# A change to a kernel

A Trainium2 kernel in Tile. Each change is traced through the code before it is run; then its result is given, and at the end why.

## The inputs

From the reference program:

~~~python
D_MODEL = 1024
BATCH = 1
SEQ = 512
DEPTH = 2
HEAD_DIM = 64
N_SB_HEADS = 4
N_MOBA_HEADS = 4
N_MLA_HEADS = 4
N_NSA_HEADS = 4
N_MEM_HEADS = 4
MEM_LEN = 256
BRANCH_W = 4 * HEAD_DIM
N_BRANCHES = 5
Q_BLOCK = 128
MOBA_BLOCK = 256
MOBA_TOPK = 3
MLA_Q_RANK = 256
MLA_KV_RANK = 128
MLA_NOPE = 64
MLA_ROPE = 32
MLA_V = 64
ROPE_THETA = 10000.0
NSA_CMP_LEN = 32
NSA_CMP_STRIDE = 16
NSA_SEL_LEN = 64
NSA_TOPN = 16
NSA_WINDOW = 512
NSA_PHI_HIDDEN = 128
N_GROUPS = 4
EXPERTS_PER_GROUP = 4
N_EXPERTS = N_GROUPS * EXPERTS_PER_GROUP
D_EXPERT = 256
TOPK_IN_GROUP = 2
DEEPNORM_ALPHA = (2.0 * DEPTH) ** 0.25
DEEPNORM_BETA = (8.0 * DEPTH) ** -0.25
LN_EPS = 1e-5
RMS_EPS = 1e-6
NEG = -1e30
BIG = 1e30
IN_TOTAL = sum(IN_SIZES)
IN_SPLITS = tuple(int(c) for c in np.cumsum(IN_SIZES)[:-1])
kernel_name = 'hybrid_gated_sparse_mixers_hmoe'
~~~

The reference program's inputs, by name, type and shape:

~~~text
x: float32 [1, 512, 1024]
mem: float32 [1, 256, 1024]
w_in: float32 [2, 1024, 2860]
g_cq: float32 [2, 256]
g_ckv: float32 [2, 128]
w_uq: float32 [2, 256, 384]
w_ukv: float32 [2, 128, 512]
nsa_pe: float32 [2, 32, 64]
w_phi_k1: float32 [2, 2048, 128]
w_phi_k2: float32 [2, 128, 64]
w_phi_v1: float32 [2, 2048, 128]
w_phi_v2: float32 [2, 128, 64]
w_mem_kv: float32 [2, 1024, 512]
w_br: float32 [2, 5, 256, 1024]
w_gate: float32 [2, 5, 1024, 1024]
b_gate: float32 [2, 5, 1024]
w_out: float32 [2, 1024, 1024]
ln1_g: float32 [2, 1024]
ln1_b: float32 [2, 1024]
w_rg: float32 [2, 1024, 4]
b_rg: float32 [2, 4]
w_re: float32 [2, 4, 1024, 4]
b_re: float32 [2, 4, 4]
w_up: float32 [2, 16, 1024, 512]
w_down: float32 [2, 16, 256, 1024]
ln2_g: float32 [2, 1024]
ln2_b: float32 [2, 1024]
~~~

## The kernel

This version passes the check below. Parts that the changes do not touch are left out, as marked.

~~~python
import math
from contextlib import ExitStack
import numpy as np
import concourse.bass as bass
import concourse.tile as tile
from concourse import mybir
F32 = mybir.dt.float32
F32R = mybir.dt.float32r
BF16 = mybir.dt.bfloat16
I32 = mybir.dt.int32
U32 = mybir.dt.uint32
AF = mybir.ActivationFunctionType
ALU = mybir.AluOpType
AX = mybir.AxisListType
P = 128
D = 1024
S = 512
NT = 4
KT = 8
DEPTH = 2
MEM = 256
ALPHA = (2.0 * DEPTH) ** 0.25
LN_EPS = 1e-5
RMS_EPS = 1e-6
NCMP = 31
BIGN = 1e33
CAP = 128
NE = 16
DE = 256
SLOPES = [2.0 ** (-2.0 * (h + 1)) for h in range(4)]
# ... lines 31 to 42 left out
    half = 16
# ... lines 44 to 61 left out
class Trunk:
    def __init__(self, tc, A, C, out, dbg=None, upto=None):
        self.tc, self.nc, self.A, self.C, self.out = tc, tc.nc, A, C, out
        self.dbg, self.upto = dbg or {}, upto
        self.uid = 0
    def nm(self, s):
        self.uid += 1
        return f"{s}_{self.uid}"
    def dump(self, name, ap):
        if name in self.dbg:
            self.nc.sync.dma_start(self.dbg[name], ap)
    def sb(self, pool, shape, tag, dt=F32):
        return pool.tile(shape, dt, tag=tag, name=self.nm(tag))
    def ps(self, tag, shape=(P, 512)):
        return self.pp[tag].tile(list(shape), F32, tag=tag, name=self.nm(tag))
    def hi(self, out, in_, scale=None, eng="act"):
        nc = self.nc
        if eng == "act":
            if scale is None:
                nc.scalar.copy(out, in_)
            elif isinstance(scale, float):
                nc.scalar.activation(out, in_, AF.Copy, scale=scale)
            else:
                nc.scalar.activation(out, in_, AF.Copy, scale=scale)
        else:
            if scale is None:
                nc.vector.tensor_copy(out, in_)
            else:
                nc.vector.tensor_scalar(out, in_, scale, None, ALU.mult)
    def lo(self, out, in_, hi, scale=None, eng="dve"):
        nc = self.nc
        e = nc.vector if eng == "dve" else nc.gpsimd
        if scale is None:
            e.tensor_tensor(out, in_, hi.bitcast(F32), ALU.subtract)
        else:
            e.scalar_tensor_tensor(out, in_, scale, hi.bitcast(F32), ALU.mult, ALU.subtract)
    def mm(self, out, lhsT, rhs, start, stop):
        self.nc.tensor.matmul(out, lhsT, rhs, start=start, stop=stop)
    def mm3(self, out, ah, al, bh, bl, start, stop):
        self.mm(out, ah, bh, start, False)
        self.mm(out, ah, bl, False, False)
        self.mm(out, al, bh, False, stop)
    def tr(self, out, in_, k=P):
        self.nc.tensor.transpose(out, in_, self.ident[:k, :k])
    def load_w(self, src, shape, tag="rw", pool=None):
        t = self.sb(pool or self.wp, [P, 1024 if tag == "rw" else 256], tag)
        n = 1
        for x in shape:
            n *= x
        v = t[:, :n]
        if len(shape) == 2:
            v = v.rearrange("p (a b) -> p a b", a=shape[0])
        if src is not None:
            self.nc.sync.dma_start(v, src)
        return v
    def split_w(self, raw, tag="wh", eng="dve", pool=None):
        a, b = raw.shape[1:]
        n = a * b if tag == "bh" else 1024
        t = self.sb(pool or self.wp, [P, 2, n], tag, F32R)
        h, l = (t[:, i, : a * b].rearrange("p (a b) -> p a b", a=a) for i in range(2))
        self.hi(h, raw)
        self.lo(l, raw, h, eng=eng)
        return h, l
    def cols(self, w, c0, n):
        return w[:, c0 : c0 + n].rearrange("(k p) c -> p k c", p=P)
    def fm_tile(self, wh, wl, M=P, N=S, x=None, cut=1):
        o = self.ps("f")
        xh, xl = (self.xh, self.xl) if x is None else x
        for c in range(cut):
            n = slice(c * N // cut, (c + 1) * N // cut)
            for k in range(KT):
                for m, (a, b) in enumerate(((wh, xh), (wh, xl), (wl, xh))):
                    self.nc.tensor.matmul(o[:M, n], a[:, k, :M], b[:, k, n], start=c + k + m == 0, stop=k == KT - 1 and m == 2,
                                          skip_group_check=cut > 1)
        return o
    def fm_chunk(self, w, c0, use, n=2, cut=1):
        for j in range(n):
            h, l = self.split_w(self.load_w(self.cols(w, c0 + j * P, P), (KT, P)))
            use(j, self.fm_tile(h, l, cut=cut))
    def tm_chunk(self, w, c0, use, x=None, nt=NT, outer="k"):
        xh, xl = (self.xh, self.xl) if x is None else x
        o = [self.ps("f") for _ in range(nt // 2)]
        hl = {}
        def part(g, kk, t):
            if g not in hl:
                hl[g] = self.split_w(self.load_w(w[512 * g : 512 * g + 512, c0 : c0 + 256].rearrange("(k p) c -> p k c", p=P), (4, 256)))
            h, l = hl[g]
            k = 4 * g + kk
            sl = slice(t * P, (t + 1) * P)
            d = o[t // 2][:, 256 * (t % 2) : 256 * (t % 2) + 256]
            for m, (a, b) in enumerate(((xh, h), (xh, l), (xl, h))):
                self.nc.tensor.matmul(d, a[:, k, sl], b[:, kk, :], start=k == 0 and m == 0 and t % 2 == 0,
                                      stop=k == KT - 1 and m == 2, skip_group_check=True)
# ... lines 155 to 160 left out
    def q_stack(self, ps, rows, scale):
        q = self.sb(self.ap, [P, S], "qk", F32R)
        other = self.H2[rows.start == 0]
        self.hi(q[rows, :], ps[rows, :S], scale)
        self.lo(q[other, :], ps[rows, :S], q[rows, :], scale)
        return q
    def k_pair(self, ps, n=S):
        kh = [self.sb(self.ap, [P, S], "qk", F32R) for _ in range(2)]
        kl = self.sb(self.ap, [P, S], "qk", F32R)
        for r, k in zip(self.H2, kh):
            other = self.H2[r.start == 0]
            self.hi(k[r, :n], ps[r, :n])
            self.hi(k[other, :n], ps[r, :n])
            self.lo(kl[r, :n], ps[r, :n], k[r, :n])
        return [(kh[0], kl, self.H2[0]), (kh[1], kl, self.H2[1])]
    def v_split(self, ps, nh=4):
        v = self.sb(self.ap, [P, nh, P], "v", F32R)
        src = ps[:, : nh * 64].rearrange("p (h d) -> p h d", d=64)
        self.hi(v[:, :, 0:64], src)
        self.lo(v[:, :, 64:128], src, v[:, :, 0:64])
        return v
    def score_block(self, i, L, passes, strip, slope=1.0, gate=None, causal=False):
        nc = self.nc
        s = self.ps("s")
        sl = slice(i * P, (i + 1) * P)
        n = len(passes)
        for j, (qq, kk) in enumerate(passes):
# ... lines 188 to 206 left out
    def to_pt(self, e, nb, dst):
        t = self.ps("pt")
        for b in range(nb):
            self.tr(t[:, b * P : (b + 1) * P], e[:, b * P : (b + 1) * P])
        src = t[:, : nb * P].rearrange("p (b q) -> p b q", q=P)
        h, l = dst
        self.hi(h, src)
        self.lo(l, src, h)
    def pv_out(self, pv, o32, at):
        tmp = self.sb(self.ap, [P, S], "ot")
        self.nc.scalar.copy(tmp[0:64, :], pv[64:128, :S])
        self.nc.vector.tensor_tensor(o32[at, :], pv[0:64, :S], tmp[0:64, :], ALU.add)
    def o_split(self, o32):
        o = self.sb(self.gp, [P, 2, S], "oh", F32R)
        h, l = o[:, 0, :], o[:, 1, :]
        self.hi(h, o32)
        self.lo(l, o32, h)
        return h, l
    def o_tile(self):
        return self.sb(self.gp, [P, S], "oo")
    def pt_tiles(self):
        h = self.sb(self.ap, [P, 13 * P], "pth", F32R)
        l = self.sb(self.ap, [P, 13 * P], "ptl", F32R)
        return h, l
    def causal_dst(self, pt, i, rev=False):
        out = []
        for t in pt:
            v = t.rearrange("p (c q) -> p c q", q=P)
            a = v[:, i : i + 3 * i + 1 : 3, :]
            out.append(a)
        return out
    def causal_pv(self, pv, pt, vt, start, stop):
        for j in range(NT):
            n = S - P * j
            c0 = (j + 3 * j) * P
            for m, t in enumerate(pt):
                self.mm(pv[:, P * j : S], vt(j), t[:, c0 : c0 + n], start and j == 0 and m == 0, stop and j == NT - 1 and m == 1)
    def causal_head(self, passes, vt, strip=0, slope=1.0):
        pt = self.pt_tiles()
        for i in range(NT):
            L = P * (i + 1)
            e = self.score_block(i, L, passes, self.strip[:, 384 - P * i : 512] if strip == 0 else None, slope, causal=strip == 1)
            self.to_pt(e, i + 1, self.causal_dst(pt, i))
        pv = self.ps("pv")
        self.causal_pv(pv, pt, vt, True, True)
        return pv
    def std_passes(self, q, k, qr=None):
        kh, kl, r = k
        return [(lambda sl: q[:, sl], lambda sl: kh[:, sl]), (lambda sl: q[r, sl], lambda sl: kl[r, sl])]
    def mem_kv(self, l):
        A = self.A
# ... lines 258 to 280 left out
        def __init__(self, tiles):
            self.tiles = tiles
        def __getitem__(self, at):
            return self.tiles[at[1]][:, at[2]]
    def mem_q(self, l, cut=1):
        self.mq = []
        def use(j, ps):
            for r in self.H2:
                self.mq.append(self.q_stack(ps, r, -0.125))
        self.fm_chunk(self.A["w_in"][l], 2604, use, cut=cut)
        yield
# ... lines 292 to 309 left out
    def sb_v(self, l, outer="k"):
        self.sv = []
        self.tm_chunk(self.A["w_in"][l], 512, lambda t, ps: self.sv.append(self.v_split(ps)), outer=outer)
        yield
    def sb_qkv(self, l):
        w = self.A["w_in"][l]
        self.sq, self.sk = [], []
        def useq(j, ps):
            for r in self.H2:
                self.sq.append(self.q_stack(ps, r, 0.125))
        def usek(j, ps):
            self.sk += self.k_pair(ps)
        self.fm_chunk(w, 0, useq)
        yield
        self.fm_chunk(w, 256, usek)
        yield
    def sb_att(self, l, out):
        nc = self.nc
        for pr in range(2):
            o32 = self.o_tile()
            out.append(o32)
            for hh in range(2):
# ... lines 332 to 334 left out
                for i in range(NT):
                    L = P * (i + 1)
# ... lines 337 to 357 left out
        def useq(j, ps):
            for r in self.H2:
                self.bq.append(self.q_stack(ps, r, -0.125 / SLOPES[len(self.bq)]))
        def usek(j, ps):
            self.bk += self.k_pair(ps)
# ... lines 363 to 368 left out
    def moba_att(self, l, out):
        for pr in range(2):
            o32 = self.o_tile()
            out.append(o32)
            for hh in range(2):
                h = 2 * pr + hh
                q, k = self.bq[h], self.bk[h]
                pv = self.causal_head(self.std_passes(q, k), lambda j: self.bv[j][:, h, :], 0, SLOPES[h])
                self.pv_out(pv, o32, self.H2[hh])
                yield
            self.dump(f"o_moba{pr}_{l}", o32)
    def mla_qkv(self, l):
        nc, A = self.nc, self.A
        w = A["w_in"][l]
        SC = -(96.0 ** -0.5)
# ... lines 384 to 406 left out
        u = self.sb(self.wp, [P, 2, 1024], "wh", F32R)
# ... lines 408 to 432 left out
        yield
        def normed(c, js):
            rb = self.ps("s")
            for t in range(NT):
                self.tr(rb[:, t * P : (t + 1) * P], rk[:, c + 2 * t : c + 2 * t + 1].to_broadcast([P, P]))
            for j in js:
                x, g = cq[j], self.pcol[:, 40 + j : 41 + j]
                nc.vector.tensor_tensor(x, x, rb, ALU.mult)
                cc[j] = self.sb(self.ap, [P, 2, S], "cp", F32R)
                self.hi(cc[j][:, 0, :], x, g)
                self.lo(cc[j][:, 1, :], x, cc[j][:, 0, :], g)
# ... lines 444 to 499 left out
    def mla_att(self, l, out):
        for pr in range(2):
            o32 = self.o_tile()
            out.append(o32)
            for hh in range(2):
                h = 2 * pr + hh
                (qa, qb), (ka, kb) = self.lq[h], self.lk[h]
                K = slice(0, 96)
# ... lines 508 to 525 left out
        def tile_of(c0, c1):
            raw = self.load_w(None, (KT, P))
            nc.sync.dma_start(raw[:, :, 0:64], self.cols(w, 2208 + c0, 64))
            nc.sync.dma_start(raw[:, :, 64:128], self.cols(w, 2208 + c1, 64))
            return self.fm_tile(*self.split_w(raw))
# ... lines 531 to 581 left out
        kk = tile_of(128, 256)
# ... lines 583 to 602 left out
        def useq(j, ps):
            for r in self.H2:
                self.nq.append(self.q_stack(ps, r, -0.125 / SLOPES[len(self.nq)]))
# ... lines 606 to 684 left out
    def setup(self):
        nc, C = self.nc, self.C
        cp = self.cp
        def ld(name, shape, src=None, tag=None):
            t = cp.tile(shape, F32, tag=tag or name, name=tag or name)
            nc.scalar.dma_start(t, C[name] if src is None else src)
            return t
# ... lines 692 to 697 left out
        self.zeros = cp.tile([P, 1], F32, tag="zeros", name="zeros")
        nc.vector.memset(self.zeros, 0.0)
        self.ones = cp.tile([P, 2], F32, tag="ones", name="ones")
        nc.vector.memset(self.ones, 1.0)
        self.mhalf = cp.tile([P, 16], F32, tag="mhalf", name="mhalf")
# ... lines 703 to 705 left out
        self.trib = cp.tile([P, P], BF16, tag="trib", name="trib")
        nc.vector.tensor_copy(self.trib, tri)
        self.onesb = cp.tile([P, P], BF16, tag="onesb", name="onesb")
        nc.vector.memset(self.onesb, 1.0)
        self.gate = cp.tile([P, NT, 12], F32, tag="gate", name="gate")
# ... lines 711 to 718 left out
        ps = self.ps("f")
# ... lines 720 to 724 left out
    def x_tile(self, src, t):
        for g in range(2):
            x = self.ps("f")
            for j in range(4):
                self.tr(x[:, j * P : (j + 1) * P], src[:, (4 * g + j) * P : (4 * g + j + 1) * P])
            v = x.rearrange("p (k q) -> p k q", q=P)
            h = self.xh[:, 4 * g : 4 * g + 4, t * P : (t + 1) * P]
            self.hi(h, v)
            self.lo(self.xl[:, 4 * g : 4 * g + 4, t * P : (t + 1) * P], v, h)
    @staticmethod
    def weave(*parts):
        at = sorted(((j + 0.5 + 0.01 * i) / n, i) for i, (g, n) in enumerate(parts) for j in range(n))
        for _, i in at:
            next(parts[i][0], None)
        for g, _ in parts:
            for _ in g:
                pass
    def start(self, l):
        A = self.A
# ... lines 744 to 762 left out
    def mixer(self, l):
# ... lines 764 to 766 left out
        for n, (b, att, na) in enumerate(seq):
            outs.append((b, []))
            parts = [(att(l, outs[n][1]), na)]
            if n > 0:
                parts.append((self.gates(l, *outs[n - 1], n == 1), 8))
            if nxt[n] is not None:
                parts.append((nxt[n][0](l), nxt[n][1]))
            self.weave(*parts)
        return outs[-1]
    def new_x(self):
        self.xh = self.sb(self.base, [P, KT, S], "xh", F32R)
        self.xl = self.sb(self.base, [P, KT, S], "xl", F32R)
    def fill_rows(self, n, after):
        with self.tc.issue_after(after.ins):
            self.nc.gpsimd.dma_start(self.xd[n * CAP : (n + 1) * CAP, :].rearrange("p (a c) -> p a c", c=S),
                                     self.rope.unsqueeze(1).to_broadcast([P, 2, S]))
    def norm(self, x, s1, sq):
        nc = self.nc
        mv = self.sb(self.rp, [P, 4], "mv")
        nc.vector.tensor_scalar(mv[:, 0:1], s1, -1.0 / D, None, ALU.mult)
        nc.scalar.activation(sq, x, AF.Square, bias=mv[:, 0:1], accum_out=mv[:, 1:2])
        nc.vector.tensor_scalar(mv[:, 1:2], mv[:, 1:2], 1.0 / D, LN_EPS, ALU.mult, ALU.add)
        nc.gpsimd.tensor_tensor(mv[:, 2:3], mv[:, 1:2], self.mhalf[:, 0:1], ALU.pow)
        nc.vector.tensor_tensor(mv[:, 3:4], mv[:, 0:1], mv[:, 2:3], ALU.mult)
        return mv[:, 0:1], mv[:, 2:3], mv[:, 3:4]
    def affine(self, out, x, gb):
        self.nc.vector.tensor_tensor(out, x, gb[0], ALU.mult)
        self.nc.gpsimd.tensor_tensor(out, out, gb[1], ALU.add)
    def ln_params(self, which, l, pool, tag):
        t = self.sb(pool, [P, 2, D], tag)
        for j, n in enumerate(("g", "b")):
            self.nc.scalar.dma_start(t[:, j, :], self.A[f"ln{which}_{n}"][l].unsqueeze(0).to_broadcast([P, D]))
        return t[:, 0, :], t[:, 1, :]
    def w_out(self, l, h_dram):
        nc, A, tc = self.nc, self.A, self.tc
        mg = self.mg
        with tc.tile_pool(name=f"wo{l}", bufs=1, reuse_waits="tile") as wop:
            wop = self.bufs(wop)
            w = A["w_out"][l]
            wt = []
            for k in range(KT):
                own = k < self.nwh
                h, lw = self.split_w(self.load_w(w[k * P : (k + 1) * P, :], (1, D)), "wh" if own else "wo", pool=self.wp if own else wop)
                wt.append((h[:, 0, :], lw[:, 0, :]))
            self.router_w(l, wop)
            gb = self.ln_params(1, l, wop, "lnp")
            mh = self.sb(self.base, [P, KT, S], "xh", F32R)
            ml = self.sb(self.base, [P, KT, S], "xl", F32R)
            for f in range(KT):
                self.hi(mh[:, f, :], mg[:, f, :], 0.5)
                self.lo(ml[:, f, :], mg[:, f, :], mh[:, f, :], 0.5)
            self.h1 = self.sb(self.base, [P, NT, D], "mg")
            self.route_start()
            for t in range(NT):
                hr = self.sb(wop, [P, D], "hr")
                nc.scalar.dma_start(hr, h_dram[t * P : (t + 1) * P, :])
                sl = slice(t * P, (t + 1) * P)
                s = self.sb(self.rp, [P, 4], "s1")
                lp = self.ps("pt")
                for half in range(2):
                    c = slice(512 * half, 512 * half + 512)
                    o = self.ps("f")
                    for k in range(KT):
                        self.mm3(o, mh[:, k, sl], ml[:, k, sl], wt[k][0][:, c], wt[k][1][:, c], k == 0, k == KT - 1)
                    nc.vector.scalar_tensor_tensor(hr[:, c], hr[:, c], ALPHA, o, ALU.mult, ALU.add, accum_out=s[:, half : half + 1])
                    self.logits(lp, hr, half, wop)
                nc.vector.tensor_tensor(s[:, 2:3], s[:, 0:1], s[:, 1:2], ALU.add)
                nmu, r, shift = self.norm(hr, s[:, 2:3], self.h1[:, t, :])
                lg = self.lg[:, t, :]
                nc.vector.scalar_tensor_tensor(lg, self.rb[:, 1, :], nmu, lp[:, :20], ALU.mult, ALU.add)
                nc.vector.scalar_tensor_tensor(lg, lg, r, self.rb[:, 0, :], ALU.mult, ALU.add)
                nc.scalar.activation(hr, hr, AF.Identity, bias=shift, scale=r)
                self.affine(self.h1[:, t, :], hr, gb)
                self.route(t, lg)
    def router_w(self, l, pool):
        nc, A = self.nc, self.A
        raw = self.sb(pool, [P, KT, 20], "wr0")
        nc.scalar.dma_start(raw[:, :, 0:4], A["w_rg"][l].rearrange("(k p) g -> p k g", p=P))
        for g in range(4):
            nc.scalar.dma_start(raw[:, :, 4 + 4 * g : 8 + 4 * g], A["w_re"][l, g].rearrange("(k p) e -> p k e", p=P))
        rb = self.sb(pool, [P, 20], "rb0")
        nc.scalar.dma_start(rb[:, 0:4], A["b_rg"][l].unsqueeze(0).to_broadcast([P, 4]))
        nc.scalar.dma_start(rb[:, 4:20], A["b_re"][l].rearrange("g e -> (g e)").unsqueeze(0).to_broadcast([P, 16]))
        self.wr = self.sb(pool, [P, KT, 20], "wr")
        nc.vector.tensor_tensor(self.wr, raw, self.pcol[:, 43:51].unsqueeze(2).to_broadcast([P, KT, 20]), ALU.mult)
        o = self.ps("s")
        for k in range(KT):
            self.mm(o[:, :20], self.pcol[:, 51 + k : 52 + k].to_broadcast([P, P]), raw[:, k, :], k == 0, k == KT - 1)
        for k in range(KT):
            self.mm(o[:, 32:52], self.ones[:, 0:1].to_broadcast([P, P]), self.wr[:, k, :], k == 0, k == KT - 1)
        self.rb = self.sb(pool, [P, 2, 20], "rb")
        nc.vector.tensor_tensor(self.rb[:, 0, :], o[:, :20], rb, ALU.add)
        nc.vector.tensor_copy(self.rb[:, 1, :], o[:, 32:52])
    def logits(self, o, x, half, pool):
        xT = self.sb(pool, [P, 4, P], "h1T")
        ps = self.ps("s")
        for j in range(4):
            k = 4 * half + j
            self.tr(ps[:, j * P : (j + 1) * P], x[:, k * P : (k + 1) * P])
        self.nc.scalar.copy(xT, ps.rearrange("p (k q) -> p k q", q=P))
        for j in range(4):
            k = 4 * half + j
            self.mm(o[:, :20], xT[:, j, :], self.wr[:, k, :], k == 0, k == KT - 1)
    def route_start(self):
        rp = self.rp
        self.lg = self.sb(rp, [P, NT, 20], "lg")
        self.gm = self.sb(rp, [P, NT], "gm")
        self.ev = self.sb(rp, [P, NT, 2], "ev")
        self.M = self.sb(rp, [P, NT, 2, 16], "M")
        self.rank = self.sb(rp, [P, NT, 16], "rank")
        self.sidx = self.sb(rp, [P, NT, 2], "sidx", I32)
        self.cb = self.sb(rp, [P, NT + 1, 16], "cb", BF16)
        self.nc.vector.memset(self.cb[:, 0, :], 0.0)
        self.scat = []
    def first_max(self, v, mx, oh, name):
        V = self.nc.vector
        k = self.sb(self.rp, [P, 8], name)
        V.tensor_reduce(mx, v, AX.X, ALU.max)
        V.tensor_scalar(k[:, 0:4], v, mx, None, ALU.is_equal)
        V.tensor_tensor_reduce(k[:, 0:4], k[:, 0:4], self.vec[:, 1:5], 1.0, 0.0, ALU.mult, ALU.max, accum_out=k[:, 4:5])
        V.tensor_scalar(oh, k[:, 0:4], k[:, 4:5], None, ALU.is_equal)
    def route(self, t, lg):
        nc, rp = self.nc, self.rp
        V = nc.vector
        goh = self.sb(rp, [P, 4], "goh")
        self.first_max(lg[:, 0:4], self.gm[:, t : t + 1], goh, "gk")
        t4 = self.sb(rp, [P, 4, 4], "t4")
        V.tensor_tensor(t4, lg[:, 4:20].rearrange("p (g e) -> p e g", g=4), goh.unsqueeze(1).to_broadcast([P, 4, 4]), ALU.mult)
        el = self.sb(rp, [P, 4], "el")
        V.tensor_reduce(el, t4, AX.X, ALU.add)
# ... lines 897 to 900 left out
        M = self.M[:, t]
# ... lines 902 to 907 left out
        rk = self.ps("pt")
        self.mm(rk[:, :16], self.onesb, self.cb[:, t, :], True, False)
        self.mm(rk[:, :16], self.trib, mb, False, True)
        rank = self.rank[:, t, :]
        slot = self.sb(rp, [P, 16], "slot")
# ... lines 913 to 920 left out
        for c in range(2):
            i = nc.gpsimd.indirect_dma_start(
                out=self.xd[:, :], out_offset=bass.IndirectOffsetOnAxis(ap=self.sidx[:, t, c : c + 1], axis=0),
                in_=self.h1[:, t, :], in_offset=None, bounds_check=NE * CAP - 1, oob_is_err=False)
            for o in self.scat:
                self.tc.declare_no_dep(i.ins, o.ins, reason="rows of other tokens")
            self.scat.append(i)
    def route_rest(self):
        nc, rp = self.nc, self.rp
        V = nc.vector
        tot = self.ps("pt")
        self.mm(tot[:, :16], self.onesb, self.cb[:, NT, :], True, True)
        cnt = self.sb(rp, [P, 2], "cnt")
        V.tensor_reduce(cnt[:, 0:1], tot[:, :16], AX.X, ALU.max)
        self.cnt = self.sb(rp, [P, 1], "cnti", I32)
        V.tensor_copy(self.cnt, cnt[:, 0:1])
        tmp = self.sb(self.ep, [P, NT, 2, 16], "rbig")
        tm2 = self.sb(self.ep, [P, NT, 2, 16], "rbig")
        w = self.sb(rp, [P, 8, NT, 2], "rw")
        V.tensor_tensor(tmp, self.M, self.rank.unsqueeze(2).to_broadcast([P, NT, 2, 16]), ALU.mult)
        V.tensor_reduce(w[:, 0], tmp, AX.X, ALU.add)
        V.tensor_tensor(tm2, self.M.rearrange("p t c e -> p (t c) e"), self.vec[:, 8:24].unsqueeze(1).to_broadcast([P, NT * 2, 16]), ALU.mult)
        V.tensor_reduce(w[:, 1], tm2, AX.X, ALU.add)
        V.tensor_tensor(w[:, 2], w[:, 0], w[:, 1], ALU.subtract)
        V.tensor_scalar(w[:, 3], w[:, 2], float(self.cap), None, ALU.is_ge)
        V.tensor_scalar(w[:, 2], w[:, 2], float(self.cap - 1), None, ALU.min)
        V.tensor_tensor(w[:, 2], w[:, 2], w[:, 1], ALU.add)
        self.gidx = self.sb(rp, [P, NT, 2], "gidx", I32)
        V.tensor_copy(self.gidx, w[:, 2])
        eg = self.sb(rp, [P, NT, 4], "eg")
        V.tensor_tensor(eg, self.lg[:, :, 0:4], self.gm.unsqueeze(2).to_broadcast([P, NT, 4]), ALU.subtract)
        nc.scalar.activation(eg, eg, AF.Exp)
        V.tensor_reduce(w[:, 4, :, 0], eg, AX.X, ALU.add)
        e = w[:, 5]
        V.tensor_tensor(e, self.ev, self.ev[:, :, 0:1].to_broadcast([P, NT, 2]), ALU.subtract)
        nc.scalar.activation(e, e, AF.Exp)
        V.tensor_reduce(w[:, 4, :, 1], e, AX.X, ALU.add)
        V.tensor_tensor(w[:, 6, :, 0], w[:, 4, :, 0], w[:, 4, :, 1], ALU.mult)
        V.reciprocal(w[:, 6, :, 0], w[:, 6, :, 0])
        V.tensor_tensor(e, e, w[:, 6, :, 0:1].to_broadcast([P, NT, 2]), ALU.mult)
        wo = w[:, 7]
        V.tensor_tensor(wo, e, w[:, 3], ALU.mult)
        self.wc = self.sb(rp, [P, NT, 2], "wc")
        V.tensor_tensor(self.wc, e, wo, ALU.subtract)
        V.tensor_scalar(wo, wo, 1.0 / ALPHA, None, ALU.mult)
        V.tensor_tensor(tmp, self.M, wo.unsqueeze(3).to_broadcast([P, NT, 2, 16]), ALU.mult)
        self.ow = self.sb(rp, [P, NT, 16], "ow")
        V.tensor_tensor(self.ow, tmp[:, :, 0], tmp[:, :, 1], ALU.add)
    def swiglu(self, ps, pool):
        nc = self.nc
        t = self.sb(pool, [P, DE], "sw")
        nc.scalar.activation(t, ps[:, :DE], AF.Tanh, scale=0.5)
        nc.vector.scalar_tensor_tensor(t, t, 1.0, ps[:, :DE], ALU.add, ALU.mult)
        nc.vector.tensor_tensor(t, t, ps[:, DE : 2 * DE], ALU.mult)
        return t
    def past_capacity(self, l):
        nc, A = self.nc, self.A
        h1T = self.sb(self.base, [P, KT, S], "xh")
        for t in range(NT):
            for g in range(2):
                ps = self.ps("f")
                for j in range(4):
                    self.tr(ps[:, j * P : (j + 1) * P], self.h1[:, t, (4 * g + j) * P : (4 * g + j + 1) * P])
                nc.scalar.copy(h1T[:, 4 * g : 4 * g + 4, t * P : (t + 1) * P], ps.rearrange("p (k q) -> p k q", q=P))
        wt = self.sb(self.base, [P, 2, 2048], "xl")
        for e in range(NE):
            ups = [self.ps("s"), self.ps("s"), self.ps("pt"), self.ps("pt")]
            for half in range(2):
                wu = wt[:, half].rearrange("p (k f) -> p k f", k=4)
                nc.sync.dma_start(wu, A["w_up"][l, e, 512 * half : 512 * half + 512, :].rearrange("(k p) f -> p k f", p=P))
                for t in range(NT):
                    for k in range(4):
                        self.mm(ups[t], h1T[:, 4 * half + k, t * P : (t + 1) * P], wu[:, k, :], half + k == 0, half * k == 3)
            wd = wt[:, 0].rearrange("p (k f) -> p k f", k=2)
            nc.sync.dma_start(wd, A["w_down"][l, e].rearrange("(k p) f -> p k f", p=P))
            for t in range(NT):
                hh = self.swiglu(ups[t], self.ep)
                tp = self.ps("pv")
                for j in range(2):
                    self.tr(tp[:, j * P : (j + 1) * P], hh[:, j * P : (j + 1) * P])
                hT = self.sb(self.ep, [P, DE], "hTf")
                nc.vector.tensor_scalar(hT, tp[:, :DE], 0.5, None, ALU.mult)
                for half in range(2):
                    c = slice(512 * half, 512 * half + 512)
                    y = self.ps("f")
                    for j in range(2):
                        self.mm(y, hT[:, j * P : (j + 1) * P], wd[:, j, c], j == 0, j == 1)
                    nc.vector.scalar_tensor_tensor(self.h1[:, t, c], y, self.ow[:, t, e : e + 1], self.h1[:, t, c], ALU.mult, ALU.add)
    def expert_loads(self, l, e):
        nc, A = self.nc, self.A
        out = []
        for j in range(6):
            pool, tag = self.slots[self.nraw % len(self.slots)]
            self.nraw += 1
            t = self.sb(pool, [P, 1024], tag)
            if j < 4:
                v = t.rearrange("p (k f) -> p k f", k=2)
                nc.sync.dma_start(v, A["w_up"][l, e, 256 * j : 256 * j + 256, :].rearrange("(k p) f -> p k f", p=P))
            else:
                v = t.rearrange("p (k f) -> p k f", k=1)
                nc.sync.dma_start(v, A["w_down"][l, e, P * (j - 4) : P * (j - 3), :].rearrange("(k p) f -> p k f", p=P))
            out.append(v)
        return out
    def expert_split(self, raw, n):
        tag, pool = ("wh", self.wp) if self.nhi % (self.nwh + self.neh) < self.nwh else ("eh", self.ep)
        self.nhi += 1
        return self.split_w(raw, tag, "pool" if n in self.pool_lo else "dve", pool)
    def experts(self, l, pre):
        nc = self.nc
        xT = self.sb(self.base, [P, 2, 2, KT, P], "xh", F32R)
        yb = self.sb(self.base, [P, 4, D], "xl")
        for e in range(NE):
            raws = pre[e] if e in pre else self.expert_loads(l, e)
            xe = yb[:, 2 + e % 2, :]
            self.xq.dma_start(xe, self.xd[e * CAP : (e + 1) * CAP, :])
            xh, xl = xT[:, e % 2, 0], xT[:, e % 2, 1]
            for g in range(2):
                x = self.ps("s")
                for j in range(4):
                    k = 4 * g + j
                    self.tr(x[:, j * P : (j + 1) * P], xe[:, k * P : (k + 1) * P])
                v = x.rearrange("p (k q) -> p k q", q=P)
                self.hi(xh[:, 4 * g : 4 * g + 4, :], v)
                self.lo(xl[:, 4 * g : 4 * g + 4, :], v, xh[:, 4 * g : 4 * g + 4, :])
            up = self.ps("f")
            for j in range(4):
                h, lw = self.expert_split(raws[j], j)
                for kk in range(2):
                    k = 2 * j + kk
                    self.mm(up, xh[:, k, :], h[:, kk, :], k == 0, False)
                    self.mm(up, xh[:, k, :], lw[:, kk, :], False, False)
                    self.mm(up, xl[:, k, :], h[:, kk, :], False, k == KT - 1)
            hh = self.swiglu(up, self.ep)
            tp = self.ps("pv")
            for j in range(2):
                self.tr(tp[:, j * P : (j + 1) * P], hh[:, j * P : (j + 1) * P])
            hT = self.sb(self.ep, [P, 2, DE], "hT", F32R)
            self.hi(hT[:, 0, :], tp[:, :DE], 0.5)
            self.lo(hT[:, 1, :], tp[:, :DE], hT[:, 0, :], 0.5)
            y = [self.ps("pt"), self.ps("pt")]
            for j in range(2):
                h, lw = self.expert_split(raws[4 + j], 4 + j)
                js = slice(j * P, (j + 1) * P)
                for half in range(2):
                    c = slice(512 * half, 512 * half + 512)
                    self.mm(y[half], hT[:, 0, js], h[:, 0, c], j == 0, False)
                    self.mm(y[half], hT[:, 0, js], lw[:, 0, c], False, False)
                    self.mm(y[half], hT[:, 1, js], h[:, 0, c], False, j == 1)
            yo = yb[:, e % 2, :]
            nc.scalar.copy(yo[:, :512], y[0])
            nc.scalar.copy(yo[:, 512:], y[1])
            self.yq.dma_start(self.yd[e * CAP : (e + 1) * CAP, :], yo)
    def combine(self, l):
        nc = self.nc
        gb = self.ln_params(2, l, self.wp, "wh")
        for t in range(NT):
            ys = []
            for c in range(2):
                y = self.sb(self.ap, [P, D], ("pth", "ptl", "cp", "cp")[2 * (t % 2) + c])
                nc.gpsimd.indirect_dma_start(
                    out=y, out_offset=None, in_=self.yd[:, :],
                    in_offset=bass.IndirectOffsetOnAxis(ap=self.gidx[:, t, c : c + 1], axis=0),
                    bounds_check=NE * CAP - 1, oob_is_err=False)
                ys.append(y)
            h = self.h1[:, t, :]
            s = self.sb(self.rp, [P, 4], "s1")
            nc.vector.scalar_tensor_tensor(h, ys[0], self.wc[:, t, 0:1], h, ALU.mult, ALU.add)
            nc.vector.scalar_tensor_tensor(h, ys[1], self.wc[:, t, 1:2], h, ALU.mult, ALU.add, accum_out=s[:, 0:1])
            _, r, shift = self.norm(h, s[:, 0:1], ys[0])
            nc.scalar.activation(h, h, AF.Identity, bias=shift, scale=r)
            self.affine(h, h, gb)
            if l == DEPTH - 1:
                nc.sync.dma_start(self.out[0, t * P : (t + 1) * P, :], h)
            else:
                nc.sync.dma_start(self.hd[t * P : (t + 1) * P, :], h)
                if "h2" in self.dbg:
                    nc.sync.dma_start(self.dbg["h2"][t * P : (t + 1) * P, :], h)
                if t == 0:
                    self.new_x()
                    self.layer_cols(l + 1)
                self.x_tile(h, t)
    def layer(self, l):
        nc, tc = self.nc, self.tc
        with tc.tile_pool(name=f"gat{l}", bufs=1, reuse_waits="tile") as gp:
            self.gp = self.bufs(gp)
            with tc.tile_pool(name=f"att{l}", bufs=1, reuse_waits="tile") as ap:
                self.ap = self.bufs(ap)
                self.start(l)
                last = self.mixer(l)
            for _ in self.gates(l, *last, False):
                pass
        with tc.tile_pool(name=f"pre{l}", bufs=1, reuse_waits="tile") as pre:
            pre = self.bufs(pre)
            self.nraw = self.nhi = 0
            self.slots = [(pre, "rp")] * self.BUFS["rp"] + [(self.wp, "rw")] * self.nrw
            early = [self.expert_loads(l, 0)]
            self.w_out(l, self.A["x"][0] if l == 0 else self.hd)
            with tc.tile_pool(name=f"exp{l}", bufs=1, reuse_waits="tile") as ep:
                self.ep = self.bufs(ep)
                self.slots += [(self.ep, "re")] * self.BUFS["re"]
                for e in range(1, len(self.slots) // 6):
                    early.append(self.expert_loads(l, e))
                self.route_rest()
                if "h1" in self.dbg:
                    self.dump("h1", self.h1)
                    self.dump("lg", self.lg)
                n = nc.values_load(self.cnt[0:1, 0:1], min_val=0, max_val=S)
                with tc.If(n > self.cap):
                    self.past_capacity(l)
                for t in range(NT):
                    nc.scalar.activation(self.h1[:, t, :], self.h1[:, t, :], AF.Copy, scale=ALPHA)
                self.experts(l, dict(enumerate(early)))
    BUFS = dict(rb=2, bh=2, gt=2, oo=4, oh=2, qk=14, v=6, ne=3, st=6, ot=2, mt=3, cp=2, uw=3,
                wo=5, hr=2, h1T=2, mv=2, s1=2, sw=2, hT=2, rp=10, re=13, eh=1, rtmp=2, rbig=2)
    nrw, nwh = 3, 3
    neh = BUFS["eh"]
    pool_lo = (2,)
    qs = "pp"
    class _Pool:
        def __init__(self, pool, bufs):
            self.pool, self.bufs = pool, bufs
        def tile(self, shape, dt, tag, name):
            return self.pool.tile(shape, dt, tag=tag, name=name, bufs=self.bufs.get(tag, 1))
    def bufs(self, pool):
        return self._Pool(pool, self.BUFS)
    def run(self):
        tc, nc = self.tc, self.nc
        self.cap = getattr(self, "cap", CAP)
        with ExitStack() as ctx:
            self.cp = ctx.enter_context(tc.tile_pool(name="const", bufs=1))
            self.wp = self._Pool(ctx.enter_context(tc.tile_pool(name="wts", bufs=1)), dict(rw=self.nrw, wh=self.nwh))
            self.rp = self.bufs(ctx.enter_context(tc.tile_pool(name="route", bufs=1)))
            self.base = self._Pool(ctx.enter_context(tc.tile_pool(name="base", bufs=1)), {})
            dp = ctx.enter_context(tc.tile_pool(name="rows", bufs=1, space=bass.MemoryType.DRAM))
            self.xd = dp.tile([NE * CAP, D], F32, tag="xd", name="xd")
            self.yd = dp.tile([NE * CAP, D], F32, tag="yd", name="yd")
            self.hd = dp.tile([S, D], F32, tag="hd", name="hd")
            self.pp = {}
            for tag, n in (("f", 3), ("s", 2), ("pt", 2), ("pv", 1)):
                self.pp[tag] = ctx.enter_context(tc.tile_pool(name=f"ps_{tag}", bufs=n, space=bass.MemoryType.PSUM))
            self.xq = {'s': nc.sync, 'a': nc.scalar, 'p': nc.gpsimd}[self.qs[0]]
            self.yq = {'s': nc.sync, 'a': nc.scalar, 'p': nc.gpsimd}[self.qs[1]]
            self.setup()
            for l in range(DEPTH):
                self.layer(l)
                if self.upto == f"l{l}":
                    break
            with tc.tile_pool(name="tail", bufs=1, reuse_waits="tile") as ap:
                self.ap = self.bufs(ap)
                self.combine(l)
_INS = ["x", "mem", "w_in", "g_cq", "g_ckv", "w_uq", "w_ukv", "nsa_pe", "w_phi_k1", "w_phi_k2", "w_phi_v1", "w_phi_v2",
        "w_mem_kv", "w_br", "w_gate", "b_gate", "w_out", "ln1_g", "ln1_b", "w_rg", "b_rg", "w_re", "b_re", "w_up", "w_down",
        "ln2_g", "ln2_b"]
def kernel(**inputs):
# ... lines 1175 to 1178 left out
    from concourse.bass_utils import run_bass_kernel_spmd as _run
    nc = _bacc.Bacc("TRN2", target_bir_lowering=False, num_devices=1)
    arrays, A, C = {}, {}, {}
    for name in _INS:
        a = _np.ascontiguousarray(inputs[name])
        arrays[f"in_{name}_dram"] = a
        A[name] = nc.dram_tensor(f"in_{name}_dram", a.shape, _mybir.dt.from_np(a.dtype), kind="ExternalInput").ap()
    for name, a in host_constants().items():
        arrays[f"const_{name}_dram"] = a
        C[name] = nc.dram_tensor(f"const_{name}_dram", a.shape, _mybir.dt.from_np(a.dtype), kind="ExternalInput").ap()
    out = nc.dram_tensor("out_0_dram", (1, S, D), _mybir.dt.float32, kind="ExternalOutput").ap()
    with _tile.TileContext(nc) as tc:
        Trunk(tc, A, C, out).run()
    r = _run(nc, [arrays], core_ids=[0])
    return r.results[0]["out_0_dram"]
~~~

## The check

Each version is built for the chip and then run in the instruction-level simulator with its race detector on. The run must end, and the outputs must be finite and agree with the reference within bounds. A version can fail by a data race, a semaphore race, a deadlock, NaN or inf, wrong values, a read of memory that it has not written, or a refusal by the build. The simulator fills memory that was never written with NaN and refuses most reads of bytes that still belong to an earlier tile. Tile gives a tile its slot at its first write; tiles of one tag take their slots in the order in which the code first writes them, while other ready work may be reordered; a deadlock over slots is found when the kernel is built.

## Change 1, to the kernel above

~~~diff
--- before.py
+++ after.py
@@ -1006,12 +1006,11 @@
                     for j in range(2):
                         self.mm(y, hT[:, j * P : (j + 1) * P], wd[:, j, c], j == 0, j == 1)
                     nc.vector.scalar_tensor_tensor(self.h1[:, t, c], y, self.ow[:, t, e : e + 1], self.h1[:, t, c], ALU.mult, ALU.add)
-    def expert_loads(self, l, e):
+    def load_pieces(self, l, n):
         nc, A = self.nc, self.A
-        out = []
-        for j in range(6):
-            pool, tag = self.slots[self.nraw % len(self.slots)]
-            self.nraw += 1
+        while len(self.pieces) < min(n, 6 * NE):
+            e, j = divmod(len(self.pieces), 6)
+            pool, tag = self.slots[len(self.pieces) % len(self.slots)]
             t = self.sb(pool, [P, 1024], tag)
             if j < 4:
                 v = t.rearrange("p (k f) -> p k f", k=2)
@@ -1019,57 +1018,76 @@
             else:
                 v = t.rearrange("p (k f) -> p k f", k=1)
                 nc.sync.dma_start(v, A["w_down"][l, e, P * (j - 4) : P * (j - 3), :].rearrange("(k p) f -> p k f", p=P))
-            out.append(v)
-        return out
+            self.pieces.append(v)
     def expert_split(self, raw, n):
         tag, pool = ("wh", self.wp) if self.nhi % (self.nwh + self.neh) < self.nwh else ("eh", self.ep)
         self.nhi += 1
         return self.split_w(raw, tag, "pool" if n in self.pool_lo else "dve", pool)
-    def experts(self, l, pre):
+    def rows_in(self, e, q):
+        return q.dma_start(self.yb[:, 2 + e % 2, :], self.xd[e * CAP : (e + 1) * CAP, :])
+    def expert_x(self, e):
+        xe = self.yb[:, 2 + e % 2, :]
+        xh, xl = self.xT[:, e % 2, 0], self.xT[:, e % 2, 1]
+        for g in range(2):
+            x = self.ps("s")
+            for j in range(4):
+                k = 4 * g + j
+                self.tr(x[:, j * P : (j + 1) * P], xe[:, k * P : (k + 1) * P])
+            v = x.rearrange("p (k q) -> p k q", q=P)
+            self.hi(xh[:, 4 * g : 4 * g + 4, :], v)
+            self.lo(xl[:, 4 * g : 4 * g + 4, :], v, xh[:, 4 * g : 4 * g + 4, :])
+    def expert_up(self, l, e, j):
+        if j == 0:
+            self.up[e] = self.ps("f")
+        xh, xl = self.xT[:, e % 2, 0], self.xT[:, e % 2, 1]
+        self.load_pieces(l, 6 * e + j + 1)
+        h, lw = self.expert_split(self.pieces[6 * e + j], j)
+        for kk in range(2):
+            k = 2 * j + kk
+            self.mm(self.up[e], xh[:, k, :], h[:, kk, :], k == 0, False)
+            self.mm(self.up[e], xh[:, k, :], lw[:, kk, :], False, False)
+            self.mm(self.up[e], xl[:, k, :], h[:, kk, :], False, k == KT - 1)
+    def expert_down(self, l, e, j, hT, y):
+        self.load_pieces(l, 6 * e + 5 + j)
+        h, lw = self.expert_split(self.pieces[6 * e + 4 + j], 4 + j)
+        js = slice(j * P, (j + 1) * P)
+        for half in range(2):
+            c = slice(512 * half, 512 * half + 512)
+            self.mm(y[half], hT[:, 0, js], h[:, 0, c], j == 0, False)
+            self.mm(y[half], hT[:, 0, js], lw[:, 0, c], False, False)
+            self.mm(y[half], hT[:, 1, js], h[:, 0, c], False, j == 1)
+    def experts(self, l):
         nc = self.nc
-        xT = self.sb(self.base, [P, 2, 2, KT, P], "xh", F32R)
-        yb = self.sb(self.base, [P, 4, D], "xl")
+        self.up = {}
+        self.expert_x(0)
+        for j in range(4):
+            self.expert_up(l, 0, j)
         for e in range(NE):
-            raws = pre[e] if e in pre else self.expert_loads(l, e)
-            xe = yb[:, 2 + e % 2, :]
-            self.xq.dma_start(xe, self.xd[e * CAP : (e + 1) * CAP, :])
-            xh, xl = xT[:, e % 2, 0], xT[:, e % 2, 1]
-            for g in range(2):
-                x = self.ps("s")
-                for j in range(4):
-                    k = 4 * g + j
-                    self.tr(x[:, j * P : (j + 1) * P], xe[:, k * P : (k + 1) * P])
-                v = x.rearrange("p (k q) -> p k q", q=P)
-                self.hi(xh[:, 4 * g : 4 * g + 4, :], v)
-                self.lo(xl[:, 4 * g : 4 * g + 4, :], v, xh[:, 4 * g : 4 * g + 4, :])
-            up = self.ps("f")
-            for j in range(4):
-                h, lw = self.expert_split(raws[j], j)
-                for kk in range(2):
-                    k = 2 * j + kk
-                    self.mm(up, xh[:, k, :], h[:, kk, :], k == 0, False)
-                    self.mm(up, xh[:, k, :], lw[:, kk, :], False, False)
-                    self.mm(up, xl[:, k, :], h[:, kk, :], False, k == KT - 1)
-            hh = self.swiglu(up, self.ep)
+            more = e + 1 < NE
+            hh = self.swiglu(self.up[e], self.ep)
+            if more:
+                self.expert_x(e + 1)
+                if e + 2 < NE:
+                    self.rows_in(e + 2, self.xq)
+                self.expert_up(l, e + 1, 0)
             tp = self.ps("pv")
             for j in range(2):
                 self.tr(tp[:, j * P : (j + 1) * P], hh[:, j * P : (j + 1) * P])
             hT = self.sb(self.ep, [P, 2, DE], "hT", F32R)
             self.hi(hT[:, 0, :], tp[:, :DE], 0.5)
             self.lo(hT[:, 1, :], tp[:, :DE], hT[:, 0, :], 0.5)
+            if more:
+                self.expert_up(l, e + 1, 1)
             y = [self.ps("pt"), self.ps("pt")]
             for j in range(2):
-                h, lw = self.expert_split(raws[4 + j], 4 + j)
-                js = slice(j * P, (j + 1) * P)
-                for half in range(2):
-                    c = slice(512 * half, 512 * half + 512)
-                    self.mm(y[half], hT[:, 0, js], h[:, 0, c], j == 0, False)
-                    self.mm(y[half], hT[:, 0, js], lw[:, 0, c], False, False)
-                    self.mm(y[half], hT[:, 1, js], h[:, 0, c], False, j == 1)
-            yo = yb[:, e % 2, :]
-            nc.scalar.copy(yo[:, :512], y[0])
-            nc.scalar.copy(yo[:, 512:], y[1])
+                self.expert_down(l, e, j, hT, y)
+            yo = self.yb[:, e % 2, :]
+            for half in range(2):
+                nc.scalar.copy(yo[:, 512 * half : 512 * half + 512], y[half])
             self.yq.dma_start(self.yd[e * CAP : (e + 1) * CAP, :], yo)
+            if more:
+                for j in (2, 3):
+                    self.expert_up(l, e + 1, j)
     def combine(self, l):
         nc = self.nc
         gb = self.ln_params(2, l, self.wp, "wh")
@@ -1111,28 +1129,32 @@
                 pass
         with tc.tile_pool(name=f"pre{l}", bufs=1, reuse_waits="tile") as pre:
             pre = self.bufs(pre)
-            self.nraw = self.nhi = 0
-            self.slots = [(pre, "rp")] * self.BUFS["rp"] + [(self.wp, "rw")] * self.nrw
-            early = [self.expert_loads(l, 0)]
+            self.nhi, self.pieces = 0, []
+            nrp, nre = self.BUFS["rp"], self.BUFS["re"]
+            self.slots = [(pre, "rp")] * nrp
+            self.load_pieces(l, nrp)
             self.w_out(l, self.A["x"][0] if l == 0 else self.hd)
             with tc.tile_pool(name=f"exp{l}", bufs=1, reuse_waits="tile") as ep:
                 self.ep = self.bufs(ep)
-                self.slots += [(self.ep, "re")] * self.BUFS["re"]
-                for e in range(1, len(self.slots) // 6):
-                    early.append(self.expert_loads(l, e))
+                self.slots += [(self.ep, "re")] * nre + [(self.wp, "rw")] * self.nrw
+                self.load_pieces(l, nrp + self.nfirst)
+                self.xT = self.sb(self.base, [P, 2, 2, KT, P], "xh", F32R)
+                self.yb = self.sb(self.base, [P, 4, D], "xl")
+                for e in range(2):
+                    i = self.rows_in(e, nc.sync)
+                with tc.issue_after(i.ins):
+                    self.load_pieces(l, nrp + nre + self.nrw)
                 self.route_rest()
-                if "h1" in self.dbg:
-                    self.dump("h1", self.h1)
-                    self.dump("lg", self.lg)
                 n = nc.values_load(self.cnt[0:1, 0:1], min_val=0, max_val=S)
                 with tc.If(n > self.cap):
                     self.past_capacity(l)
                 for t in range(NT):
                     nc.scalar.activation(self.h1[:, t, :], self.h1[:, t, :], AF.Copy, scale=ALPHA)
-                self.experts(l, dict(enumerate(early)))
+                self.experts(l)
     BUFS = dict(rb=2, bh=2, gt=2, oo=4, oh=2, qk=14, v=6, ne=3, st=6, ot=2, mt=3, cp=2, uw=3,
                 wo=5, hr=2, h1T=2, mv=2, s1=2, sw=2, hT=2, rp=10, re=13, eh=1, rtmp=2, rbig=2)
     nrw, nwh = 3, 3
+    nfirst = 4
     neh = BUFS["eh"]
     pool_lo = (2,)
     qs = "pp"
~~~

### Trace

1. The hunks in order.
- `expert_loads` becomes `load_pieces(l, n)`: loads pieces up to index n into `self.pieces`, slot list entry `len(self.pieces) % len(self.slots)`; tags rp, re, rw.
- `rows_in`: DMA of `xd` rows into `self.yb[:, 2 + e % 2, :]` (tag xl), on a given queue.
- `expert_x`, `expert_up`, `expert_down`: the old loop body cut into parts; PSUM tags s, f, pt; SBUF tags xh, wh, eh.
- `experts`: software pipeline; x and up of expert e+1 interleave with down of expert e.
- `layer`: slots reordered to rp(10), re(13), rw(3); `self.xT` (tag xh) and `self.yb` (tag xl) are created, and two `rows_in` issued on `nc.sync`, before `route_rest` and `tc.If`; further loads under `issue_after`; debug dumps removed.
- `nfirst = 4`.

2. Slot counts of the base pool: `self.base = self._Pool(..., {})` and `bufs=self.bufs.get(tag, 1)`, so tags xh and xl each have one slot. A tile of tag xl must be released, after all its accessors, before the next tile of tag xl can be first written.

3. Order of tiles of tag xl in the passing code: `ml` (w_out), then `wt = self.sb(self.base, [P, 2, 2048], "xl")` in `past_capacity`, inside the If, then `yb` in `experts`, first written by `self.xq.dma_start(xe, ...)` after the If. Each lifetime ends before the next starts.

4. Order after the change: `ml`, then `self.yb`, whose first write is `rows_in(0, nc.sync)`, that is `q.dma_start(self.yb[:, 2 + e % 2, :], self.xd[...])`, written before `self.route_rest()` and before `with tc.If(n > self.cap)`. `yb` takes the single xl slot once `ml` is released at the last `mm3` of w_out. Then `wt` is first written inside the If by `nc.sync.dma_start(wu, A["w_up"]...)`.

5. Can `wt` get a slot? It needs `yb` released. The accessors of `yb` include `self.tr(x[...], xe[...])` in `expert_x(0)` through `expert_x(15)`, the copies `nc.scalar.copy(yo[...], y[half])` and the last `self.yq.dma_start(self.yd[...], yo)`, all in `self.experts(l)`, which the code places after the If. The If block is scheduled as one unit, with nothing from outside interleaved into it.

6. Could all of `experts` be moved ahead of the If, so that `yb` is released first? SBUF data alone does not forbid it: `experts` reads `xd`, not `h1`. The PSUM tags do. Tiles of one tag are first written in code order. `past_capacity` writes `ps = self.ps("f")`, `ups` on s and pt, and `tp = self.ps("pv")` inside the If; `expert_x(0)` writes `x = self.ps("s")` later in code, so that tile follows the s tiles of the If. The cycle: `wt` first write waits for the release of `yb`; the release of `yb` waits for the transposes of `expert_x(0)`, which read it; those transposes first-write an s tile that comes after `ups[0]`, `ups[1]` of the If; the matmuls `self.mm(ups[t], h1T[...], wu[:, k, :], ...)` that first-write those read `wt`. Nothing in this ring can start.

7. Does the runtime condition matter? `past_capacity` is traced and allocated whether or not `n > self.cap` holds at run time, so the allocation of `wt` is part of the build on every input. The ring arises in layer 0 already. This is a deadlock over the xl slot, found at build.

8. Tag xh. `self.xT` is created before the If, but its first write is `self.hi(xh[...], v)` in `expert_x(0)`, after the If. `h1T` (xh) is first written inside the If by `nc.scalar.copy(h1T[...])`. A slot goes at the first write, so the order is `mh`, `h1T`, `xT`, and `h1T` ends with the last up matmul of the If. No conflict on this tag.

9. Raw piece slots before the If. `load_pieces(l, 10)` runs with 10 entries: pieces 0 to 9 on rp. After the list grows to 26, pieces 10 to 13 go to re, then 14 to 22 re, 23 to 25 rw. rp uses 10 of 10, re 13 of 13, rw 3 of 3. w_out's rw tiles are read by `split_w` in w_out and are finished. `past_capacity` uses tags sw, hTf, xh, xl and no rp, re, rw, so holding these across the If blocks nothing in it.

10. Raw pieces in the loop. Prologue: `expert_up(l, 0, j)` consumes pieces 0 to 3. Trip e=0: 6, 7, then down 4, 5, then 8, 9. Trip e=3: `expert_up(l, 4, 2)` loads piece 26 on rp; piece 0 was split in the prologue, so a slot is free. Trip e=3 earlier consumed 24, 25, 22, 23. Trip e=4: `expert_up(l, 5, 0)` asks for n=31, loading 28, 29, 30; predecessors 2, 3, 4 are long consumed. From piece 26 on, at most two loaded pieces wait beside the one being used, against a ring of 26. Last trip e=15: `expert_down` j=1 has n=96, index 95, within `6 * NE`.

11. Halves of `yb` and `xT`. Trip e: `expert_x(e+1)` reads `yb[:, 2 + (e+1) % 2]`; `rows_in(e+2)` overwrites `yb[:, 2 + e % 2]`, last read by `expert_x(e)` in the previous trip or prologue, so the write follows that read in code and Tile orders it. `expert_x(e+1)` overwrites `xT[:, (e+1) % 2]`, last read by the up matmuls of e-1, completed in code by trip e-2. Expert 0 and 1 rows come from the early `rows_in`, after the scatters of `route` into `xd`, a tracked DRAM pool tile. Rows for e=15 load at trip 13. Every read has its writer.

12. PSUM in the pipeline. f has 3 slots, with `up[e]` and `up[e+1]` live: 2. `up[e+1]` opens with `start` at k=0 on trip e and stops at k=7 at the end of trip e; the interleaved writes go to the pv and pt tiles. The Trainium skill, "PSUM — Partial Sum Buffer", states that a group's first matmul clears written-bits only in its own bank, so separate tiles of 512 fp32 leave the open group intact. `swiglu(self.up[e])` is read after its stop.

13. wh and eh: each `expert_split` tile is read by the matmuls right after it in the same call, so the rotation of 3 plus 1 never holds more than it has. Shapes and engines of the split are unchanged. No tile grows.

14. The weighing. Steps 8 to 13 close. Steps 4 to 7 give one fault, certain on every schedule and met before any simulation: the early `rows_in` gives `yb` the only xl slot across the If, in which `wt` needs it. The forecast is a slot deadlock reported when the kernel is built.

Verdict before the run: it deadlocks (chance of passing: 4 in 100).

### Result

The version deadlocked.

~~~text
DeadlockException: Deadlock detected!
Tile wh_1598_7973 (needed by I-7974, InstTensorCopy from kernel.py::81) is waiting for a slot of tag 'wh' of pool 'wts' (bufs=3); all of that tag's slots are held by wh_1590_7917, wh_1591_7926, wh_1592_7935.
Tile eh_1605_8008 (needed by I-8009, InstTensorCopy from kernel.py::81) is waiting for a slot of tag 'eh' of pool 'exp0' (bufs=1); all of that tag's slots are held by eh_1593_7944.
Tile rp_1658_8321 (needed by I-8322, InstDMACopy from kernel.py::1017) is waiting for a slot of tag 'rp' of pool 'pre0' (bufs=10); all of that tag's slots are held by rp_1039_5389, rp_1040_5391, rp_1041_5393, rp_1042_5395, rp_1043_5397, rp_1044_5399, rp_1648_8275, rp_1650_8286, rp_1656_8317, rp_1657_8319.
Tile xl_1202_6185 (needed by I-6135, BassTileConditionalBlock from kernel.py::1149) is waiting for a slot of tag 'xl' of pool 'base' (bufs=1); all of that tag's slots are held by xl_1170_6058.
Tile re_1678_8418 (needed by I-8419, InstDMACopy from kernel.py::1017) is waiting for a slot of tag 're' of pool 'exp0' (bufs=13); all of that tag's slots are held by re_1165_6049, re_1166_6051, re_1167_6053, re_1168_6055, re_1171_6061, re_1172_6063, re_1173_6065, re_1174_6067, re_1175_6069, re_1176_6071, re_1177_6073, re_1178_6075, re_1179_6077.
Tile rw_1722_8629 (needed by I-8630, InstDMACopy from kernel.py::1017) is waiting for a slot of tag 'rw' of pool 'wts' (bufs=3); all of that tag's slots are held by rw_1180_6079, rw_1181_6081, rw_1182_6083.
If the tiles on a line above must be live at the same time, raise bufs= for their tag or give some of them another tag.
  line 1212, in kernel: with _tile.TileContext(nc) as tc:
~~~

## Trying a fix

Steps 4 to 7 found it: xl_1170_6058 is `yb`, holding the one xl slot; xl_1202_6185 is `wt`, needed by conditional block I-6135. The wh, eh, rp, re and rw lines follow from it. `past_capacity` needs storage without a second xl tile: the idle output half of `yb`.

~~~diff
--- before.py
+++ after.py
@@ -983,14 +983,16 @@
                     self.tr(ps[:, j * P : (j + 1) * P], self.h1[:, t, (4 * g + j) * P : (4 * g + j + 1) * P])
                 nc.scalar.copy(h1T[:, 4 * g : 4 * g + 4, t * P : (t + 1) * P], ps.rearrange("p (k q) -> p k q", q=P))
-        wt = self.sb(self.base, [P, 2, 2048], "xl")
+        wt = self.yb[:, 0:2, :]
         for e in range(NE):
             ups = [self.ps("s"), self.ps("s"), self.ps("pt"), self.ps("pt")]
             for half in range(2):
-                wu = wt[:, half].rearrange("p (k f) -> p k f", k=4)
-                nc.sync.dma_start(wu, A["w_up"][l, e, 512 * half : 512 * half + 512, :].rearrange("(k p) f -> p k f", p=P))
+                wu = [wt[:, i, :].rearrange("p (k f) -> p k f", k=2) for i in range(2)]
+                for i in range(2):
+                    r0 = 512 * half + 256 * i
+                    nc.sync.dma_start(wu[i], A["w_up"][l, e, r0 : r0 + 256, :].rearrange("(k p) f -> p k f", p=P))
                 for t in range(NT):
                     for k in range(4):
-                        self.mm(ups[t], h1T[:, 4 * half + k, t * P : (t + 1) * P], wu[:, k, :], half + k == 0, half * k == 3)
-            wd = wt[:, 0].rearrange("p (k f) -> p k f", k=2)
+                        self.mm(ups[t], h1T[:, 4 * half + k, t * P : (t + 1) * P], wu[k // 2][:, k % 2, :], half + k == 0, half * k == 3)
+            wd = wt
             nc.sync.dma_start(wd, A["w_down"][l, e].rearrange("(k p) f -> p k f", p=P))
             for t in range(NT):
~~~

The block now asks for no xl slot, so the ring is gone, and the early rows in `yb[:, 2:4, :]` stay untouched. Rows 0 and 1 hold 2 x 1024 = 2048 floats, exactly one half of `w_up` or all of `w_down`; the three loads of each expert take turns there, ordered by tracked reads. No space is added. The remaining risk is a fault in the pipeline or in the early loads that the deadlock hid. Chance of passing: 84 in 100.

The patched version passed the check.

The run confirms the cause: with `wt` placed in `yb`, the build ends and the check passes; the patched version was not run on a chip. The patch cures the fault and keeps the early rows. Both `w_up` halves of an expert and its `w_down` now use the same two rows, so each load waits for the matmuls that read its rows before; in the old `wt` each `w_up` half had its own part. The three loads of each expert are made by five `dma_start` calls. Whether any input entered the If is not shown.

## Why change 1 failed

The rule that decides the case comes from the code: `self.base` has an empty bufs table, so `self.bufs.get(tag, 1)` gives xl one slot, taken at a tile's first write and freed after its last accessor. In the kernel before the change `yb` was first written inside `experts`, after the If, so `wt` had ended before `yb` began.

On a chip. The build stops while the instructions are being ordered, so no program exists and nothing reaches a chip.

The trace in hindsight. Steps 4 to 7 decided it, and the message confirms the tag, its single slot and the conditional block as waiter; it shows no wait on xh, as step 8 held. The ring through the s tiles in step 6 rests on the code: the message names the block, not those tiles.

To carry over. When a first write to a tile is hoisted above a `tc.If` and its last use stays below, check whether the block allocates a tile of the same tag in the same pool. The slots of that tag must at least suffice for the tiles live across the block together with those that the block itself needs live at once.
